# A change to a kernel

A Trainium2 kernel in Tile for eight cores. Each change is traced through the code before it is run; then its result is given, and at the end why.

## The inputs

From the reference program:

~~~python
D_MODEL = 2048
BATCH = 1
SEQ = 256
DEPTH = 2
ATTN_WIDTH = D_MODEL // 2
DIFF_HEAD_DIM = 64
DIFF_HEADS = ATTN_WIDTH // (2 * DIFF_HEAD_DIM)
S5_WIDTH = D_MODEL // 2
S5_GROUP = 16
S5_GROUPS = S5_WIDTH // S5_GROUP
S5_STATE = 64
IN_WIDTH = 3 * ATTN_WIDTH + S5_WIDTH
MIX_WIDTH = ATTN_WIDTH + S5_WIDTH
Q_BLOCK = 128
RWKV_HEAD = 64
RWKV_HEADS = D_MODEL // RWKV_HEAD
DECAY_LORA = 96
AAA_LORA = 96
GATE_LORA = 256
D_FF = -(-8 * D_MODEL // (3 * 256)) * 256
N_EVEN = (DEPTH + 1) // 2
N_ODD = DEPTH // 2
RMS_EPS = 1e-6
GN_EPS = 64e-5
F32 = jnp.float32
kernel_name = "hybrid_diffattn_s5_rwkv7_sandwich"
~~~

The reference program's inputs, by name, type and shape, before any split over the cores:

~~~text
x: bfloat16 [1, 256, 2048]
norm_gains: bfloat16 [2, 4, 2048]
ev_w_in: bfloat16 [1, 2048, 4096]
ev_lambda_qk: bfloat16 [1, 4, 64]
ev_attn_subln: bfloat16 [1, 128]
ev_s5_lambda_re: bfloat16 [1, 64, 64]
ev_s5_lambda_im: bfloat16 [1, 64, 64]
ev_s5_log_dt: bfloat16 [1, 64]
ev_s5_b_re: bfloat16 [1, 64, 64, 16]
ev_s5_b_im: bfloat16 [1, 64, 64, 16]
ev_s5_c_re: bfloat16 [1, 64, 16, 64]
ev_s5_c_im: bfloat16 [1, 64, 16, 64]
ev_s5_d: bfloat16 [1, 64, 16]
ev_s5_w_glu: bfloat16 [1, 1024, 1024]
ev_w_out: bfloat16 [1, 2048, 2048]
od_mu: bfloat16 [1, 6, 2048]
od_w_r: bfloat16 [1, 2048, 2048]
od_w_k: bfloat16 [1, 2048, 2048]
od_w_v: bfloat16 [1, 2048, 2048]
od_w0: bfloat16 [1, 2048]
od_w1: bfloat16 [1, 2048, 96]
od_w2: bfloat16 [1, 96, 2048]
od_a0: bfloat16 [1, 2048]
od_a1: bfloat16 [1, 2048, 96]
od_a2: bfloat16 [1, 96, 2048]
od_g1: bfloat16 [1, 2048, 256]
od_g2: bfloat16 [1, 256, 2048]
od_k_k: bfloat16 [1, 2048]
od_k_a: bfloat16 [1, 2048]
od_r_k: bfloat16 [1, 32, 64]
od_ln_w: bfloat16 [1, 2048]
od_ln_b: bfloat16 [1, 2048]
od_w_o: bfloat16 [1, 2048, 2048]
ffn_w_gate: bfloat16 [2, 2048, 5632]
ffn_w_up: bfloat16 [2, 2048, 5632]
ffn_w_down: bfloat16 [2, 5632, 2048]
~~~

## The kernel

This version passes the check below. Parts that the changes do not touch are left out, as marked.

~~~python
import math
import numpy as np
from concourse import mybir, bass
from concourse.kernels.custom_comms.mesh import tile_mesh_allgather_device, tile_mesh_alltoall_device
BF = mybir.dt.bfloat16
F32 = mybir.dt.float32
I32 = mybir.dt.int32
U8 = mybir.dt.uint8
ALU = mybir.AluOpType
AF = mybir.ActivationFunctionType
AX = mybir.AxisListType
G8 = [list(range(8))]
C8 = ("core_a", "core_b", "hbm")
NH = 1
TT = 32 // NH
D = 2048
NF = 16
DECAY = math.exp(-0.5)
CEN = DECAY * 64.0
MAGIC = 12582912.0
def input_shard_spec():
    return {
        "ev_s5_lambda_re": (None, C8, None),
        "ev_s5_lambda_im": (None, C8, None),
        "ev_s5_log_dt": (None, C8),
        "ev_s5_b_re": (None, C8, None, None),
        "ev_s5_b_im": (None, C8, None, None),
# ... lines 28 to 33 left out
        "od_w_v": (None, None, C8),
        "od_w0": (None, C8),
        "od_w2": (None, None, C8),
        "od_a0": (None, C8),
        "od_a2": (None, None, C8),
        "od_g2": (None, None, C8),
        "od_k_k": (None, C8),
        "od_k_a": (None, C8),
        "od_r_k": (None, C8, None),
        "od_ln_w": (None, C8),
        "od_ln_b": (None, C8),
        "od_w_o": (None, C8, None),
        "ffn_w_gate": (None, None, C8),
# ... lines 47 to 49 left out
def kernel(tc, ins, outs):
    nc = tc.nc
    V, S, P, T, SY = nc.vector, nc.scalar, nc.gpsimd, nc.tensor, nc.sync
    out = outs[0]
    pid_sp = SY.partition_id()
    pid_v = V.partition_id()
    wp_cm = tc.sbuf_pool(name="wp", bufs=1)
    wp = wp_cm.__enter__()
    ps_cm = tc.psum_pool(name="ps", bufs=8)
    ps = ps_cm.__enter__()
    cp_cm = tc.sbuf_pool(name="cp", bufs=1)
    cp = cp_cm.__enter__()
    mx_cm = tc.sbuf_pool(name="mx", bufs=1)
    mx = mx_cm.__enter__()
    def pst(shape, dt=F32):
        t = ps.tile([128, 512], F32, tag="ps", name="ps")
        v = t[:]
        if dt == BF:
            v = v.bitcast(BF)
        n = 1
        for s in shape[1:]:
            n *= s
        v = v[: shape[0], :n]
        if len(shape) == 3:
            v = v.rearrange("p (a b) -> p a b", a=shape[1])
        elif len(shape) == 4:
            v = v.rearrange("p (a b c) -> p a b c", a=shape[1], b=shape[2])
        return v
    def sb(shape, dt, name, pool=None, **kw):
        return (pool or wp).tile(shape, dt, name=name, **kw)
    def lastb(ap, n):
        return ap.unsqueeze(len(ap.shape)).to_broadcast([*ap.shape, n])
    def midb(ap, n, axis=1):
        shp = list(ap.shape)
        shp.insert(axis, n)
        return ap.unsqueeze(axis).to_broadcast(shp)
    x = ins["x"][0]
    xt = sb([128, 2, D], BF, "xt", mx, tag="xtc")
    for n in range(2):
        (SY if n == 0 else S).dma_start(out=xt[:, n, :], in_=x[128 * n:128 * (n + 1), :])
    gmat = sb([128, 128], BF, "gmat")
    SY.dma_start(out=gmat[:], in_=ins["norm_gains"].rearrange("l j (f p) -> (l j f) p", p=128))
    w_in = sb([128, NF, 4, 128], BF, "w_in", mx)
    wi = ins["ev_w_in"][0]
    for j in (3, 0, 1, 2):
        for q in range(4):
            SY.dma_start(
                out=w_in[:, 4 * q:4 * q + 4, j, :],
                in_=wi[512 * q:512 * (q + 1), bass.ds(pid_sp * 128 + 1024 * j, 128)].rearrange("(f p) c -> p f c", p=128),
            )
    vec = sb([24, 128], BF, "vec")
    for r0, ap in (
        (0, ins["ev_s5_lambda_re"].rearrange("o g p -> o (g p)")),
        (4, ins["ev_s5_lambda_im"].rearrange("o g p -> o (g p)")),
        (8, ins["ev_s5_d"].rearrange("o g p -> o (g p)")),
        (9, ins["ev_attn_subln"]),
        (10, ins["od_w0"]),
        (12, ins["od_a0"]),
        (14, ins["od_k_k"]),
        (16, ins["od_k_a"]),
        (18, ins["od_ln_w"]),
        (20, ins["od_ln_b"]),
        (22, ins["od_r_k"].rearrange("o g p -> o (g p)")),
    ):
        v = ap.rearrange("o (r q) -> (o r) q", q=128)
        S.dma_start(out=vec[r0:r0 + v.shape[0], :], in_=v)
    mumat = sb([96, 128], BF, "mumat")
    S.dma_start(out=mumat[:], in_=ins["od_mu"].rearrange("o j (f p) -> (o j f) p", p=128))
    ldt = sb([4, 2], BF, "ldt")
    S.dma_start(out=ldt[:], in_=ins["ev_s5_log_dt"].rearrange("o (i h) -> (o i) h", h=2))
    bsm = sb([128, 2, 4, 16], BF, "bsm")
    csm = sb([128, 2, 64], BF, "csm")
    for k, nm in enumerate(("re", "im")):
        S.dma_start(out=bsm[:, k], in_=ins["ev_s5_b_" + nm][0].rearrange("(i g) p h -> (g p) i h", g=2))
        S.dma_start(out=csm[:, k], in_=ins["ev_s5_c_" + nm][0].rearrange("g h p -> (g h) p"))
    lq = sb([128, 4, 64], BF, "lq")
    S.dma_start(out=lq[:], in_=ins["ev_lambda_qk"][0].partition_broadcast(128))
    slope_tab = nc.inline_tensor(
        np.repeat(np.exp2(-np.arange(1, 9, dtype=np.float32)), 128).reshape(8, 128).astype(np.float32), name="slope_tab")
    slope = sb([128, 1], F32, "slope")
    SY.dma_start(out=slope[:], in_=slope_tab[bass.ds(pid_sp, 1), :].rearrange("o (p u) -> (o p) u", u=1))
    w_glu = sb([128, 8, 128], BF, "w_glu", mx)
    SY.dma_start(out=w_glu[:], in_=ins["ev_s5_w_glu"][0].rearrange("(r p) c -> p r c", p=128))
    w_out = sb([128, 2, D], BF, "w_out", mx)
    for k in range(2):
        SY.dma_start(out=w_out[:, k, :], in_=ins["ev_w_out"][0][bass.ds(pid_sp * 128 + 1024 * k, 128), :])
    def load_ffn(l):
        gu, dn = [], []
        for q in range(4):
            t = sb([128, 4, 2, 704], BF, f"gu{q}", tag=f"gu{q}")
            for k, nm in enumerate(("ffn_w_gate", "ffn_w_up")):
                SY.dma_start(out=t[:, :, k, :], in_=ins[nm][l, 512 * q:512 * (q + 1), :].rearrange("(f p) c -> p f c", p=128))
            gu.append(t)
        for q in range(3):
            t = sb([128, 2, D], BF, f"dn{q}", tag=f"dn{q}")
            if q < 2:
                SY.dma_start(out=t[:], in_=ins["ffn_w_down"][l, 256 * q:256 * (q + 1), :].rearrange("(k p) c -> p k c", p=128))
            else:
                SY.dma_start(out=t[:, 0, :], in_=ins["ffn_w_down"][l, 512:640, :])
                SY.dma_start(out=t[:64, 1, :], in_=ins["ffn_w_down"][l, 640:704, :])
            dn.append(t)
        return gu, dn
    ffn0 = load_ffn(0)
    ident = sb([128, 128], BF, "ident")
    identf = sb([128, 128], F32, "identf")
    ones = sb([128, 128], BF, "ones")
    onesf = sb([128, 128], F32, "onesf")
    V.memset(identf[:], 1.0)
    P.affine_select(out=identf[:], in_=identf[:], pattern=[[-1, 128]], compare_op=ALU.is_equal, fill=0.0, base=0, channel_multiplier=1)
    V.tensor_copy(ident[:], identf[:])
    V.memset(ones[:], 1.0)
    V.memset(onesf[:], 1.0)
    bones = sb([128, 128], BF, "bones")
    V.memset(bones[:], 0.0)
    V.memset(bones[0:64, 0:64], 1.0)
    V.memset(bones[64:128, 64:128], 1.0)
    hpi = sb([128, 1], F32, "hpi")
    V.memset(hpi[:], math.pi / 2)
    eps = {}
    for k, v in (("rms", 1e-6), ("sub", 1e-5), ("gn", 64e-5)):
        eps[k] = sb([128, 1], F32, "eps_" + k)
        V.memset(eps[k][:], v)
    def rsqrt(o, i, scale, e):
        S.activation(o, i, AF.Sqrt, scale=scale, bias=eps[e][:])
        V.reciprocal(o, o)
    m256 = sb([128, 2, 128], BF, "m256")
    V.memset(m256[:], 1.0)
    P.affine_select(out=m256[:, 0, :], in_=m256[:, 0, :], pattern=[[1, 128]], compare_op=ALU.is_gt, fill=0.0, base=0, channel_multiplier=-1)
    P.affine_select(out=m256[:, 1, :], in_=m256[:, 1, :], pattern=[[1, 128]], compare_op=ALU.is_ge, fill=0.0, base=0, channel_multiplier=-1)
    lvT, lvN = [], []
    for b in (1, 2, 4, 8, 16, 32, 64):
        nb = 128 // (2 * b)
        mi = []
        for tr in range(2):
            mf = sb([128, 128], F32, "lvf", cp, tag="mg")
            V.memset(mf[:], 1.0)
            mv = mf[:].rearrange("p (g u c) -> p g u c", g=nb, u=2)
            keep = 1 - tr
            V.memset(mv[:, :, 1 - keep, :], 0.0)
            lo = 0 if keep == 1 else b
            m3 = mf[:].rearrange("p (g c) -> p g c", g=nb)
            P.affine_select(out=m3, in_=m3, pattern=[[-2 * b, nb], [0, 2 * b]], compare_op=ALU.is_ge, fill=0.0, base=-lo, channel_multiplier=1)
            P.affine_select(out=m3, in_=m3, pattern=[[2 * b, nb], [0, 2 * b]], compare_op=ALU.is_ge, fill=0.0, base=lo + b - 1, channel_multiplier=-1)
            mu8 = sb([128, 128], I32 if False else mybir.dt.uint16, f"lv{b}_{tr}")
            V.tensor_copy(mu8[:], mf[:])
            mi.append(mu8)
        lvT.append(mi[0])
        lvN.append(mi[1])
    gains = sb([128, 2, 4, NF], F32, "gains")
    p_ = pst([128, 128], BF)
    T.transpose(p_, gmat[:], ident[:])
    V.tensor_copy(gains[:].rearrange("p l j f -> p (l j f)"), p_)
    mu = sb([128, 6, NF], F32, "mu")
    p_ = pst([128, 96], BF)
    T.transpose(p_, mumat[:], ident[:96, :96])
    V.tensor_copy(mu[:].rearrange("p j f -> p (j f)"), p_)
    pv = sb([128, 24], F32, "pv")
    p_ = pst([128, 24], BF)
    T.transpose(p_, vec[:], ident[:24, :24])
    V.tensor_copy(pv[:], p_)
    ldtb = sb([4, 2, 64], BF, "ldtb")
    V.tensor_copy(ldtb[:], lastb(ldt[:], 64))
    dts = sb([128, 4], F32, "dts")
    p_ = pst([128, 4], BF)
    T.transpose(p_, ldtb[:].rearrange("a b c -> a (b c)"), ident[:4, :4])
    S.activation(dts[:], p_, AF.Exp)
    lprod = sb([128, 2, 64], F32, "lprod")
    lsum = sb([128, 2], F32, "lsum")
    lexp = sb([128, 2], F32, "lexp")
    nlam = sb([128, 1], F32, "nlam")
    lq4 = lq[:].rearrange("p (a b) d -> p a b d", b=2)
    V.tensor_mul(lprod[:], lq4[:, :, 0, :], lq4[:, :, 1, :])
    V.reduce_sum(lsum[:], lprod[:], axis=AX.X)
    S.activation(lexp[:], lsum[:], AF.Exp)
    V.tensor_sub(nlam[:], lexp[:, 1:2], lexp[:, 0:1])
    V.tensor_scalar_add(nlam[:], nlam[:], -0.2)
    subl = sb([128, 1], F32, "subl")
    V.tensor_scalar_mul(subl[:], pv[:, 9:10], 0.8)
    disti = sb([128, 2, 256], I32, "disti", mx, tag="pe")
    abias = sb([128, 2, 256], F32, "abias", mx)
    P.iota(disti[:], pattern=[[-128, 2], [1, 256]], base=0, channel_multiplier=-1)
    V.tensor_scalar(abias[:], disti[:], slope[:], None, op0=ALU.mult)
    P.affine_select(out=abias[:], in_=abias[:], pattern=[[128, 2], [-1, 256]], compare_op=ALU.is_ge, fill=-1e30, base=0, channel_multiplier=1)
    lr = sb([128, 4], F32, "lr")
    li = pv[:, 4:8]
    V.tensor_scalar_min(lr[:], pv[:, 0:4], -1e-4)
    mag = sb([128, 4], F32, "mag")
    tmp4 = sb([128, 4], F32, "tmp4")
    V.tensor_mul(tmp4[:], lr[:], dts[:])
    S.activation(mag[:], tmp4[:], AF.Exp)
    phr = sb([128, 4], F32, "phr")
    rnd4 = sb([128, 4], F32, "rnd4")
    V.tensor_mul(phr[:], li, dts[:])
    V.tensor_scalar_mul(phr[:], phr[:], 1.0 / (2 * math.pi))
    V.tensor_scalar(rnd4[:], phr[:], MAGIC, -MAGIC, op0=ALU.add, op1=ALU.add)
    V.tensor_sub(phr[:], phr[:], rnd4[:])
    tabs = sb([128, 2, 4, 256], BF, "tabs", mx)
    ioti = sb([128, 256], I32, "ioti", mx)
    iotf = sb([128, 256], F32, "iotf", mx)
    phs = sb([128, 4, 256], F32, "phs", mx, tag="phs")
    phr_r = sb([128, 4, 256], F32, "phr_r", mx, tag="phr")
    P.iota(ioti[:], pattern=[[1, 256]], base=0, channel_multiplier=0)
    V.tensor_copy(iotf[:], ioti[:])
    for i in range(4):
# ... lines 254 to 256 left out
    TWO_PI = 6.283185
    cs4 = sb([128, 2, 4], F32, "cs4")
    ab4 = sb([128, 4], F32, "ab4")
    S.activation(cs4[:, 1, :], phr[:], AF.Sin, scale=TWO_PI)
    S.activation(ab4[:], phr[:], AF.Abs)
    S.activation(cs4[:, 0, :], ab4[:], AF.Sin, scale=-TWO_PI, bias=hpi[:])
    S.activation(tabs[:, 1], phs[:], AF.Sin, scale=TWO_PI)
    S.activation(phr_r[:], phs[:], AF.Abs)
    S.activation(tabs[:, 0], phr_r[:], AF.Sin, scale=-TWO_PI, bias=hpi[:])
    abr = sb([128, 2, 4], F32, "abr")
    V.tensor_mul(abr[:], cs4[:], midb(mag[:], 2))
# ... lines 268 to 283 left out
    bt1 = sb([128, 4, 16], F32, "bt1")
    V.tensor_mul(bb[:, 0], bsm[:, 0], lastb(fre[:, 0], 16))
    V.tensor_mul(bt1[:], bsm[:, 1], lastb(fre[:, 1], 16))
    V.tensor_sub(bb[:, 0], bb[:, 0], bt1[:])
    V.tensor_mul(bb[:, 1], bsm[:, 1], lastb(fre[:, 0], 16))
    bt2 = sb([128, 4, 16], F32, "bt2")
    V.tensor_mul(bt2[:], bsm[:, 0], lastb(fre[:, 1], 16))
    V.tensor_add(bb[:, 1], bb[:, 1], bt2[:])
    BT = sb([128, 2, 4, 128], BF, "BT", mx)
    CT = sb([128, 3, 4, 128], BF, "CT", mx)
    for k in range(2):
        bd = sb([128, 4, 8, 16], BF, f"bd{k}", mx)
        V.memset(bd[:], 0.0)
        for i in range(4):
            for hh in range(2):
                V.tensor_copy(bd[64 * hh:64 * hh + 64, i, 2 * i + hh, :], bb[64 * hh:64 * hh + 64, k, i, :])
        p_ = pst([128, 4, 128], BF)
        for i in range(4):
            T.transpose(p_[:, i, :], bd[:, i].rearrange("p a b -> p (a b)"), ident[:])
        V.tensor_copy(BT[:, k], p_)
        cd = sb([128, 8, 64], BF, f"cd{k}", mx)
        V.tensor_copy(cd[:], midb(csm[:, k], 8))
        P.affine_select(out=cd[:], in_=cd[:], pattern=[[-16, 8], [0, 64]], compare_op=ALU.is_ge, fill=0.0, base=0, channel_multiplier=1)
        P.affine_select(out=cd[:], in_=cd[:], pattern=[[16, 8], [0, 64]], compare_op=ALU.is_ge, fill=0.0, base=15, channel_multiplier=-1)
        p_ = pst([128, 4, 128], BF)
        for i in range(4):
            T.transpose(p_[:, i, :], cd[:, 2 * i:2 * i + 2, :].rearrange("p a b -> p (a b)"), ident[:])
        if k == 0:
            V.tensor_copy(CT[:, 0], p_)
            V.tensor_scalar_mul(CT[:, 1], p_, -1.0)
        else:
            V.tensor_scalar_mul(CT[:, 2], p_, -1.0)
    ssq = sb([128, 2], F32, "ssq")
    junk = sb([128, D], BF, "junk", mx, tag="jnk")
    for n in range(2):
        S.activation(junk[:], xt[:, n, :], AF.Square, accum_out=ssq[:, n:n + 1])
    rstd_p = sb([128, 2], F32, "rstd_p")
    rsqrt(rstd_p[:], ssq[:], 1.0 / D, "rms")
    rbc = sb([128, 256], F32, "rbc", mx, tag="rbc")
    for n in range(2):
        dg = sb([128, 128], F32, f"dg{n}", mx)
        V.tensor_scalar(dg[:], identf[:], rstd_p[:, n:n + 1], None, op0=ALU.mult)
        p_ = pst([128, 128])
        T.matmul(p_, lhsT=onesf[:], rhs=dg[:], start=True, stop=True)
        V.tensor_copy(rbc[:, 128 * n:128 * n + 128], p_)
    xT = sb([128, NF, 256], BF, "xT", mx)
    for q in range(4):
        p_ = pst([128, 4, 256], BF)
        for k in range(4):
            f = 4 * q + k
            for n in range(2):
                T.transpose(p_[:, k, 128 * n:128 * n + 128], xt[:, n, 128 * f:128 * f + 128], ident[:])
        if q % 2:
            V.tensor_tensor(xT[:, 4 * q:4 * q + 4, :], p_, lastb(gains[:, 0, 0, 4 * q:4 * q + 4], 256), op=ALU.mult)
        else:
            for k in range(4):
                f = 4 * q + k
                S.activation(xT[:, f, :], p_[:, k, :], AF.Copy, scale=gains[:, 0, 0, f:f + 1])
    xo32 = sb([32, D], BF, "xo32", mx, tag="xo3")
    SY.dma_start(out=xo32[:], in_=x[bass.ds(pid_sp * 32, 32), :])
    xo = [sb([128, NF, TT], F32, f"xo{h}") for h in range(NH)]
    p_ = pst([128, NF, 32], BF)
    for f in range(NF):
        T.transpose(p_[:, f, :], xo32[:, 128 * f:128 * f + 128], ident[:32, :32])
    for h in range(NH):
        V.tensor_copy(xo[h][:], p_[:, :, TT * h:TT * h + TT])
    def proj(j):
        p = pst([128, 256])
        for f in range(NF):
            T.matmul(p, lhsT=w_in[:, f, j, :], rhs=xT[:, f, :], start=(f == 0), stop=(f == NF - 1))
        return p
    uT = sb([128, 256], BF, "uT", mx)
    qT = sb([128, 256], BF, "qT", mx)
    kT = sb([128, 256], BF, "kT", mx)
    va = sb([128, 2, 128], BF, "va", mx)
    V.tensor_mul(uT[:], proj(3), rbc[:])
    V.tensor_mul(qT[:], proj(0), rbc[:])
    V.tensor_mul(kT[:], proj(1), rbc[:])
    for n in range(2):
        p = pst([128, 128])
        for f in range(NF):
            T.matmul(p, lhsT=xT[:, f, 128 * n:128 * n + 128], rhs=w_in[:, f, 2, :], start=(f == 0), stop=(f == NF - 1))
        V.tensor_scalar(va[:, n, :], p, rstd_p[:, n:n + 1], None, op0=ALU.mult)
    zz = sb([128, 2, 4, 256], BF, "zz", mx, tag="phr")
    zin = sb([128, 2, 4, 256], BF, "zin", mx, tag="phs")
    xc = sb([128, 4, 4, 256], BF, "xc", mx, tag="xtc")
    py = pst([128, 256])
    for i in range(4):
        pb = pst([128, 2, 256])
        for k in range(2):
            T.matmul(pb[:, k, :], lhsT=BT[:, k, i, :], rhs=uT[:], start=True, stop=True)
        m = sb([128, 2, 2, 256], BF, "mrot", mx, bufs=2)
        V.tensor_tensor(m[:, 0], pb, midb(tabs[:, 0, i, :], 2), op=ALU.mult)
# ... lines 377 to 385 left out
    ysum = sb([128, 256], F32, "ysum", mx, tag="ysum")
    V.scalar_tensor_tensor(ysum[:], uT[:], pv[:, 8:9], py, op0=ALU.mult, op1=ALU.add)
    sc = sb([128, 2, 2, 256], F32, "sc", mx, tag="jnk")
    pe = sb([128, 2, 2, 256], BF, "pe", mx, tag="pe")
    mxv = sb([128, 2, 2], F32, "mxv", mx)
    sm = sb([128, 2, 2], F32, "sm", mx)
# ... lines 392 to 394 left out
    for t in range(2):
        kn = 128 * (t + 1)
        for j in range(2):
            p = pst([128, 256])
            T.matmul(p[:, :kn], lhsT=qT[64 * j:64 * j + 64, 128 * t:128 * t + 128], rhs=kT[64 * j:64 * j + 64, :kn], start=True, stop=True)
            V.scalar_tensor_tensor(sc[:, t, j, :kn], p[:, :kn], 0.125, abias[:, t, :kn], op0=ALU.mult, op1=ALU.add)
        V.tensor_reduce(mxv[:, t, :], sc[:, t, :, :kn], axis=AX.X, op=ALU.max, negate=True)
        for j in range(2):
            S.activation(pe[:, t, j, :kn], sc[:, t, j, :kn], AF.Exp, bias=mxv[:, t, j:j + 1], accum_out=sm[:, t, j:j + 1])
        V.reciprocal(rs[:, t, :], sm[:, t, :])
        V.tensor_mul(rs[:, t, 1:2], rs[:, t, 1:2], nlam[:])
        V.tensor_scalar(pe[:, t, 1, :kn], pe[:, t, 1, :kn], rs[:, t, 1:2], None, op0=ALU.mult)
        V.scalar_tensor_tensor(pc[:, t, :kn], pe[:, t, 0, :kn], rs[:, t, 0:1], pe[:, t, 1, :kn], op0=ALU.mult, op1=ALU.add)
    ppt = pst([128, 3, 128], BF)
    for n, (t, kb) in enumerate(((0, 0), (1, 0), (1, 1))):
        T.transpose(ppt[:, n, :], pc[:, t, 128 * kb:128 * kb + 128], ident[:])
    V.tensor_copy(pcT[:], ppt)
    pat = pst([128, 256])
    T.matmul(pat[:, 0:128], lhsT=va[:, 0, :], rhs=pcT[:, 0, :], start=True, stop=True)
    T.matmul(pat[:, 128:256], lhsT=va[:, 0, :], rhs=pcT[:, 1, :], start=True, stop=False)
    T.matmul(pat[:, 128:256], lhsT=va[:, 1, :], rhs=pcT[:, 2, :], start=False, stop=True)
    asq = sb([128, 256], BF, "asq", mx)
    S.activation(asq[:], pat, AF.Square)
    pss = pst([128, 256])
    T.matmul(pss, lhsT=ones[:], rhs=asq[:], start=True, stop=True)
    arp = sb([128, 256], F32, "arp", mx, tag="rbc")
    rsqrt(arp[:], pss, 1.0 / 128, "sub")
    mixT = sb([128, 2, 256], BF, "mixT", mx)
    V.scalar_tensor_tensor(mixT[:, 0, :], pat, subl[:], arp[:], op0=ALU.mult, op1=ALU.mult)
    yg = sb([128, 256], BF, "yg", mx)
    S.activation(yg[:], ysum[:], AF.Gelu_apprx_tanh)
    yall = sb([128, 8, 256], BF, "yall", mx, tag="xo3")
    tile_mesh_allgather_device(tc, yall[:], yg[:], "R p f -> S p R f", replica_groups=G8)
    pg = pst([128, 256])
    for r in range(8):
        T.matmul(pg, lhsT=w_glu[:, r, :], rhs=yall[:, r, :], start=(r == 0), stop=(r == 7))
    sg = sb([128, 256], F32, "sg", mx, tag="ysum")
    S.activation(sg[:], pg, AF.Tanh, scale=0.5)
    V.tensor_scalar(sg[:], sg[:], 0.5, 0.5, op0=ALU.mult, op1=ALU.add)
    V.tensor_mul(mixT[:, 1, :], sg[:], yg[:])
    def new_send():
        return [sb([128, 8, NF, TT], BF, f"snd{h}", cp, tag=f"snd{h}") for h in range(NH)]
    def mix_out(w, rhsT, snd):
        for f in range(NF):
            p = pst([128, 256])
            for k in range(2):
                T.matmul(p, lhsT=w[:, k, 128 * f:128 * f + 128], rhs=rhsT[:, k, :], start=(k == 0), stop=(k == 1))
            pv4 = p.rearrange("p (s h t) -> p s h t", s=8, h=NH)
            for h in range(NH):
                if (f + h) % 2:
                    V.tensor_copy(snd[h][:, :, f, :], pv4[:, :, h, :])
                else:
                    S.copy(snd[h][:, :, f, :], pv4[:, :, h, :])
    def rms(o, src, n, stag):
        sq = sb([128, NF, TT], BF, "sq", cp, bufs=NH)
        S.activation(sq[:], src, AF.Square)
        p = pst([128, TT])
        for f in range(NF):
            T.matmul(p, lhsT=ones[:], rhs=sq[:, f, :], start=(f == 0), stop=(f == NF - 1))
        rsqrt(o, p, 1.0 / D, "rms")
    def reduce_norm(snd_h, h, l, j, last=False):
        rcv = sb([128, 8, NF * TT], BF, f"rcv{h}", cp, tag=f"rcv{h}")
        tile_mesh_alltoall_device(tc, rcv[:], snd_h[:].rearrange("p s f t -> p s (f t)"), replica_groups=G8)
        pm = pst([128, NF, TT])
        pm2 = pm.rearrange("p f t -> p (f t)")
        for r in range(8):
            T.matmul(pm2, lhsT=ident[:], rhs=rcv[:, r, :], start=(r == 0), stop=(r == 7))
        mg = sb([128, NF, TT], F32, "mg", cp, bufs=NH)
        r1 = sb([128, TT], F32, "r1", cp, bufs=2)
        rms(r1[:], pm, 0, "a")
        V.tensor_tensor(mg[:], pm, lastb(gains[:, l, j, :], TT), op=ALU.mult)
        V.tensor_tensor(mg[:], mg[:], midb(r1[:], NF), op=ALU.mult)
        V.tensor_add(xo[h][:], xo[h][:], mg[:])
        if last:
            return None
        ln, jn = (l, 2) if j == 1 else (l + 1, 0)
        r2 = sb([128, TT], F32, "r2", cp, bufs=2)
        rms(r2[:], xo[h][:], 0, "b")
        xg = sb([128, NF, TT], F32, "xg", cp, bufs=NH)
        V.tensor_tensor(xg[:], xo[h][:], lastb(gains[:, ln, jn, :], TT), op=ALU.mult)
        ho = sb([128, NF, TT], BF, f"ho{h}", cp, tag=f"ho{h}")
        V.tensor_tensor(ho[:], xg[:], midb(r2[:], NF), op=ALU.mult)
        ha = sb([128, 8, NF, TT], BF, f"ha{h}", cp, tag=f"ha{h}")
        tile_mesh_allgather_device(
            tc, ha[:].rearrange("p r f t -> p r (f t)"), ho[:].rearrange("p f t -> p (f t)"), "R p f -> S p R f", replica_groups=G8)
        return ho, ha
    def ffn(w, ha, snd_h, h):
        gu, dn = w
        act = sb([128, 6, 8 * TT], BF, f"act{h}", cp, tag=f"act{h}")
        for m in range(6):
            mw = 128 if m < 5 else 64
            pp = []
            for k in range(2):
                p = pst([128, 8 * TT])
                for f in range(NF):
                    T.matmul(p[:mw], lhsT=gu[f // 4][:, f % 4, k, 128 * m:128 * m + mw], rhs=ha[:, :, f, :], start=(f == 0), stop=(f == NF - 1))
                pp.append(p)
            si = sb([128, 8 * TT], BF, "si", cp, bufs=2)
            S.activation(si[:mw], pp[0][:mw], AF.Silu)
            V.tensor_tensor(act[:mw, m, :], pp[1][:mw], si[:mw], op=ALU.mult)
        for f in range(NF):
            p = pst([128, 8 * TT])
            for m in range(6):
                mw = 128 if m < 5 else 64
                T.matmul(p, lhsT=dn[m // 2][:mw, m % 2, 128 * f:128 * f + 128], rhs=act[:mw, m, :], start=(m == 0), stop=(m == 5))
            pv3 = p.rearrange("p (s t) -> p s t", s=8)
            if f % 2:
                V.tensor_copy(snd_h[:, :, f, :], pv3)
            else:
                S.copy(snd_h[:, :, f, :], pv3)
    snd = new_send()
# ... lines 506 to 511 left out
    w_rkv = sb([128, NF, 3, 256], BF, "w_rkv", rkp)
    for j, nm in enumerate(("od_w_r", "od_w_k", "od_w_v")):
        SY.dma_start(out=w_rkv[:, :, j, :], in_=ins[nm][0].rearrange("(f p) c -> p f c", p=128))
    w_l1 = sb([128, NF, 448], BF, "w_l1", rkp)
    for c0, c1, nm in ((0, 96, "od_w1"), (96, 192, "od_a1"), (192, 448, "od_g1")):
        SY.dma_start(out=w_l1[:, :, c0:c1], in_=ins[nm][0].rearrange("(f p) c -> p f c", p=128))
    w_l2 = sb([128, 4, 256], BF, "w_l2", rkq)
    SY.dma_start(out=w_l2[:96, 0, :], in_=ins["od_w2"][0])
    SY.dma_start(out=w_l2[:96, 1, :], in_=ins["od_a2"][0])
    SY.dma_start(out=w_l2[:, 2:4, :], in_=ins["od_g2"][0].rearrange("(k p) c -> p k c", p=128))
    w_o = sb([128, 2, D], BF, "w_o", rkq)
    SY.dma_start(out=w_o[:], in_=ins["od_w_o"][0].rearrange("(k p) c -> p k c", p=128))
    hs = [reduce_norm(snd[h], h, 0, 1) for h in range(NH)]
    snd = new_send()
    for h in range(NH):
        ffn(ffn0, hs[h][1], snd[h], h)
    hs = [reduce_norm(snd[h], h, 0, 3) for h in range(NH)]
    ffn1 = load_ffn(1)
    w_mu = sb([128, NF, 3, 256], BF, "w_mu", rkp)
    for f in range(NF):
        for j, mj in enumerate((0, 2, 3)):
            V.tensor_scalar(w_mu[:, f, j, :], w_rkv[:, f, j, :], mu[:, mj, f:f + 1], None, op0=ALU.mult)
    xx = [sb([128, 8, NF, TT], BF, f"xx{h}", rkp) for h in range(NH)]
    for h in range(NH):
        ha = hs[h][1]
        V.tensor_sub(xx[h][:, :, :, 1:], ha[:, :, :, :TT - 1], ha[:, :, :, 1:])
        if h > 0:
            V.tensor_sub(xx[h][:, :, :, 0], hs[h - 1][1][:, :, :, TT - 1], ha[:, :, :, 0])
        else:
            V.tensor_sub(xx[h][:, 1:, :, 0], hs[NH - 1][1][:, :7, :, TT - 1], ha[:, 1:, :, 0])
            V.tensor_scalar_mul(xx[h][:, 0, :, 0], ha[:, 0, :, 0], -1.0)
    hid = sb([128, 4, 32], BF, "hid", rkp)
    V.memset(hid[:], 0.0)
    xm = sb([128, 3, NF, 32], BF, "xm", rkp)
    for h in range(NH):
        xxo = sb([128, NF, TT], BF, f"xxo{h}", rkp)
        V.tensor_copy(xxo[:], xx[h][:, bass.ds(pid_v, 1), :, :].rearrange("p o f t -> p (o f) t"))
        for n, mj in enumerate((1, 4, 5)):
            dst = xm[:, n, :, TT * h:TT * h + TT]
            V.tensor_tensor(dst, xxo[:], lastb(mu[:, mj, :], TT), op=ALU.mult)
            V.tensor_tensor(dst, dst, hs[h][0][:], op=ALU.add)
    for mt, (c0, cw, n) in enumerate(((0, 96, 0), (96, 96, 1), (192, 128, 2), (320, 128, 2))):
# ... lines 554 to 558 left out
        elif mt == 1:
            S.copy(hid[:cw, 1, :], p[:cw])
        else:
            st = sb([128, 32], F32, "st", rkp, bufs=2)
            S.activation(st[:], p, AF.Tanh, scale=0.5)
            V.tensor_scalar(hid[:, mt, :], st[:], 0.5, 0.5, op0=ALU.mult, op1=ALU.add)
    hall = sb([128, 8, 4, 32], BF, "hall", rkq)
    tile_mesh_allgather_device(tc, hall[:].rearrange("p r a t -> p r (a t)"), hid[:].rearrange("p a t -> p (a t)"), "R p f -> S p R f", replica_groups=G8)
    def rkv(j, ct):
        p = pst([128, 8, NH, TT])
        for h in range(NH):
            for f in range(NF):
                T.matmul(p[:, :, h, :], lhsT=w_rkv[:, f, j, 128 * ct:128 * ct + 128], rhs=hs[h][1][:, :, f, :], start=(f == 0), stop=False)
            for f in range(NF):
                T.matmul(p[:, :, h, :], lhsT=w_mu[:, f, j, 128 * ct:128 * ct + 128], rhs=xx[h][:, :, f, :], start=False, stop=(f == NF - 1))
        return p.rearrange("p r h t -> p (r h t)")
    rT = sb([128, 2, 256], BF, "rT", rkq)
    kTt = sb([128, 2, 256], BF, "kTt", rkq)
    vT = sb([128, 2, 256], BF, "vT", rkq)
    for j, dst in ((1, kTt), (0, rT), (2, vT)):
        for ct in range(2):
            p = rkv(j, ct)
            if ct:
                V.tensor_copy(dst[:, ct, :], p)
            else:
                S.copy(dst[:, ct, :], p)
    rkp_cm.__exit__(None, None, None)
# ... lines 586 to 589 left out
    omka = sb([128, 2], F32, "omka", rkq)
    V.tensor_scalar_mul(hw0[:], pv[:, 10:12], 0.5)
    V.tensor_scalar_mul(ha0[:], pv[:, 12:14], 0.5)
    V.tensor_scalar(omka[:], pv[:, 16:18], -1.0, 1.0, op0=ALU.mult, op1=ALU.add)
    lw = sb([128, 2, 256], F32, "lw", rk)
    aa = sb([128, 2, 256], F32, "aa", rk)
    gT = sb([128, 2, 256], BF, "gT", rk)
    for ct in range(2):
        cs = slice(128 * ct, 128 * ct + 128)
        p = pst([128, 256])
        T.matmul(p, lhsT=w_l2[:96, 0, cs], rhs=hall[:96, :, 0, :], start=True, stop=True)
        S.activation(lw[:, ct, :], p, AF.Tanh, scale=0.5, bias=hw0[:, ct:ct + 1])
        p = pst([128, 256])
        T.matmul(p, lhsT=w_l2[:96, 1, cs], rhs=hall[:96, :, 1, :], start=True, stop=True)
        S.activation(aa[:, ct, :], p, AF.Tanh, scale=0.5, bias=ha0[:, ct:ct + 1])
        p = pst([128, 256])
        for k in range(2):
# ... lines 607 to 610 left out
    L = sb([128, 2, 256], F32, "L", rk)
    for ct in range(2):
        for n in range(2):
            sl = slice(128 * n, 128 * n + 128)
            V.tensor_tensor_scan(L[:, ct, sl], onesf[:], lw[:, ct, sl], CEN, op0=ALU.mult, op1=ALU.add)
    Lp = sb([128, 2, 256], F32, "Lp", rk)
    V.tensor_sub(Lp[:], L[:], lw[:])
    Ep = sb([128, 2, 256], F32, "Ep", rk)
    Em = sb([128, 2, 256], F32, "Em", rk)
    Epp = sb([128, 2, 256], F32, "Epp", rk)
    S.activation(Em[:], L[:], AF.Exp, scale=-1.0)
    S.activation(Epp[:], Lp[:], AF.Exp)
    S.activation(Ep[:], L[:], AF.Exp)
# ... lines 624 to 633 left out
    T.matmul(p, lhsT=bones[:], rhs=ksq[:].rearrange("p a b -> p (a b)"), start=True, stop=True)
# ... lines 635 to 659 left out
    T.matmul(p, lhsT=bones[:], rhs=rkk[:].rearrange("p a b -> p (a b)"), start=True, stop=True)
# ... lines 661 to 689 left out
        T.matmul(p2, lhsT=arT[hp, ct, n, 0, :], rhs=bnT[hp, ct, tk], start=True, stop=True)
# ... lines 691 to 693 left out
    for lv in range(1, 7):
# ... lines 695 to 755 left out
    T.matmul(pm_, lhsT=bones[:], rhs=fl(yb), start=True, stop=True)
# ... lines 757 to 761 left out
    T.matmul(pv_, lhsT=bones[:], rhs=fl3(ysq), start=True, stop=True)
# ... lines 763 to 776 left out
    obuf = nc.dram_tensor("obuf", [8, 32, D], BF)
# ... lines 778 to 788 left out
        SY.dma_start(out=out[0].rearrange("(r t) c -> r t c", r=8)[:, TT * h:TT * h + TT, :], in_=obuf[:, TT * h:TT * h + TT, :])
# ... lines 790 to 792 left out
~~~

## The check

Each version is built for the chip and then run in the instruction-level simulator with its race detector on. The run must end, and the outputs must be finite and agree with the reference within bounds. A version can fail by a data race, a semaphore race, a deadlock, NaN or inf, wrong values, a read of memory that it has not written, or a refusal by the build. The simulator fills memory that was never written with NaN and refuses most reads of bytes that still belong to an earlier tile. Tile gives a tile its slot at its first write; tiles of one tag take their slots in the order in which the code first writes them, while other ready work may be reordered; a deadlock over slots is found when the kernel is built.

## Change 1, to the kernel above

~~~diff
--- before.py
+++ after.py
@@ -88,7 +88,7 @@
     for n in range(2):
         (SY if n == 0 else S).dma_start(out=xt[:, n, :], in_=x[128 * n:128 * (n + 1), :])
     gmat = sb([128, 128], BF, "gmat")
-    SY.dma_start(out=gmat[:], in_=ins["norm_gains"].rearrange("l j (f p) -> (l j f) p", p=128))
+    S.dma_start(out=gmat[:], in_=ins["norm_gains"].rearrange("l j (f p) -> (l j f) p", p=128))
     w_in = sb([128, NF, 4, 128], BF, "w_in", mx)
     wi = ins["ev_w_in"][0]
     for j in (3, 0, 1, 2):
@@ -97,37 +97,30 @@
                 out=w_in[:, 4 * q:4 * q + 4, j, :],
                 in_=wi[512 * q:512 * (q + 1), bass.ds(pid_sp * 128 + 1024 * j, 128)].rearrange("(f p) c -> p f c", p=128),
             )
-    vec = sb([24, 128], BF, "vec")
+    vec = sb([10, 128], BF, "vec")
     for r0, ap in (
         (0, ins["ev_s5_lambda_re"].rearrange("o g p -> o (g p)")),
         (4, ins["ev_s5_lambda_im"].rearrange("o g p -> o (g p)")),
         (8, ins["ev_s5_d"].rearrange("o g p -> o (g p)")),
         (9, ins["ev_attn_subln"]),
-        (10, ins["od_w0"]),
-        (12, ins["od_a0"]),
-        (14, ins["od_k_k"]),
-        (16, ins["od_k_a"]),
-        (18, ins["od_ln_w"]),
-        (20, ins["od_ln_b"]),
-        (22, ins["od_r_k"].rearrange("o g p -> o (g p)")),
     ):
         v = ap.rearrange("o (r q) -> (o r) q", q=128)
-        S.dma_start(out=vec[r0:r0 + v.shape[0], :], in_=v)
-    mumat = sb([96, 128], BF, "mumat")
-    S.dma_start(out=mumat[:], in_=ins["od_mu"].rearrange("o j (f p) -> (o j f) p", p=128))
+        P.dma_start(out=vec[r0:r0 + v.shape[0], :], in_=v)
     ldt = sb([4, 2], BF, "ldt")
-    S.dma_start(out=ldt[:], in_=ins["ev_s5_log_dt"].rearrange("o (i h) -> (o i) h", h=2))
+    P.dma_start(out=ldt[:], in_=ins["ev_s5_log_dt"].rearrange("o (i h) -> (o i) h", h=2))
     bsm = sb([128, 2, 4, 16], BF, "bsm")
     csm = sb([128, 2, 64], BF, "csm")
     for k, nm in enumerate(("re", "im")):
-        S.dma_start(out=bsm[:, k], in_=ins["ev_s5_b_" + nm][0].rearrange("(i g) p h -> (g p) i h", g=2))
-        S.dma_start(out=csm[:, k], in_=ins["ev_s5_c_" + nm][0].rearrange("g h p -> (g h) p"))
+        P.dma_start(out=bsm[:, k], in_=ins["ev_s5_b_" + nm][0].rearrange("(i g) p h -> (g p) i h", g=2))
+        P.dma_start(out=csm[:, k], in_=ins["ev_s5_c_" + nm][0].rearrange("g h p -> (g h) p"))
     lq = sb([128, 4, 64], BF, "lq")
-    S.dma_start(out=lq[:], in_=ins["ev_lambda_qk"][0].partition_broadcast(128))
+    P.dma_start(out=lq[:], in_=ins["ev_lambda_qk"][0].partition_broadcast(128))
     slope_tab = nc.inline_tensor(
         np.repeat(np.exp2(-np.arange(1, 9, dtype=np.float32)), 128).reshape(8, 128).astype(np.float32), name="slope_tab")
     slope = sb([128, 1], F32, "slope")
     SY.dma_start(out=slope[:], in_=slope_tab[bass.ds(pid_sp, 1), :].rearrange("o (p u) -> (o p) u", u=1))
+    xo32 = sb([32, D], BF, "xo32", mx, tag="xo3")
+    SY.dma_start(out=xo32[:], in_=x[bass.ds(pid_sp * 32, 32), :])
     w_glu = sb([128, 8, 128], BF, "w_glu", mx)
     SY.dma_start(out=w_glu[:], in_=ins["ev_s5_w_glu"][0].rearrange("(r p) c -> p r c", p=128))
     w_out = sb([128, 2, D], BF, "w_out", mx)
@@ -149,6 +142,20 @@
                 SY.dma_start(out=t[:64, 1, :], in_=ins["ffn_w_down"][l, 640:704, :])
             dn.append(t)
         return gu, dn
+    vecr = sb([14, 128], BF, "vecr")
+    for r0, ap in (
+        (0, ins["od_w0"]),
+        (2, ins["od_a0"]),
+        (4, ins["od_k_k"]),
+        (6, ins["od_k_a"]),
+        (8, ins["od_ln_w"]),
+        (10, ins["od_ln_b"]),
+        (12, ins["od_r_k"].rearrange("o g p -> o (g p)")),
+    ):
+        v = ap.rearrange("o (r q) -> (o r) q", q=128)
+        SY.dma_start(out=vecr[r0:r0 + v.shape[0], :], in_=v)
+    mumat = sb([96, 128], BF, "mumat")
+    SY.dma_start(out=mumat[:], in_=ins["od_mu"].rearrange("o j (f p) -> (o j f) p", p=128))
     ffn0 = load_ffn(0)
     ident = sb([128, 128], BF, "ident")
     identf = sb([128, 128], F32, "identf")
@@ -172,64 +179,46 @@
     def rsqrt(o, i, scale, e):
         S.activation(o, i, AF.Sqrt, scale=scale, bias=eps[e][:])
         V.reciprocal(o, o)
-    m256 = sb([128, 2, 128], BF, "m256")
-    V.memset(m256[:], 1.0)
-    P.affine_select(out=m256[:, 0, :], in_=m256[:, 0, :], pattern=[[1, 128]], compare_op=ALU.is_gt, fill=0.0, base=0, channel_multiplier=-1)
-    P.affine_select(out=m256[:, 1, :], in_=m256[:, 1, :], pattern=[[1, 128]], compare_op=ALU.is_ge, fill=0.0, base=0, channel_multiplier=-1)
-    lvT, lvN = [], []
-    for b in (1, 2, 4, 8, 16, 32, 64):
-        nb = 128 // (2 * b)
-        mi = []
-        for tr in range(2):
-            mf = sb([128, 128], F32, "lvf", cp, tag="mg")
-            V.memset(mf[:], 1.0)
-            mv = mf[:].rearrange("p (g u c) -> p g u c", g=nb, u=2)
-            keep = 1 - tr
-            V.memset(mv[:, :, 1 - keep, :], 0.0)
-            lo = 0 if keep == 1 else b
-            m3 = mf[:].rearrange("p (g c) -> p g c", g=nb)
-            P.affine_select(out=m3, in_=m3, pattern=[[-2 * b, nb], [0, 2 * b]], compare_op=ALU.is_ge, fill=0.0, base=-lo, channel_multiplier=1)
-            P.affine_select(out=m3, in_=m3, pattern=[[2 * b, nb], [0, 2 * b]], compare_op=ALU.is_ge, fill=0.0, base=lo + b - 1, channel_multiplier=-1)
-            mu8 = sb([128, 128], I32 if False else mybir.dt.uint16, f"lv{b}_{tr}")
-            V.tensor_copy(mu8[:], mf[:])
-            mi.append(mu8)
-        lvT.append(mi[0])
-        lvN.append(mi[1])
     gains = sb([128, 2, 4, NF], F32, "gains")
     p_ = pst([128, 128], BF)
     T.transpose(p_, gmat[:], ident[:])
     V.tensor_copy(gains[:].rearrange("p l j f -> p (l j f)"), p_)
-    mu = sb([128, 6, NF], F32, "mu")
-    p_ = pst([128, 96], BF)
-    T.transpose(p_, mumat[:], ident[:96, :96])
-    V.tensor_copy(mu[:].rearrange("p j f -> p (j f)"), p_)
+    ssq = sb([128, 2], F32, "ssq")
+    junk = sb([128, D], BF, "junk", mx, tag="jnk")
+    for n in range(2):
+        S.activation(junk[:], xt[:, n, :], AF.Square, accum_out=ssq[:, n:n + 1])
+    rstd_p = sb([128, 2], F32, "rstd_p")
+    rsqrt(rstd_p[:], ssq[:], 1.0 / D, "rms")
+    rbc = sb([128, 256], F32, "rbc", mx, tag="rbc")
+    for n in range(2):
+        dg = sb([128, 128], F32, f"dg{n}", mx)
+        V.tensor_scalar(dg[:], identf[:], rstd_p[:, n:n + 1], None, op0=ALU.mult)
+        p_ = pst([128, 128])
+        T.matmul(p_, lhsT=onesf[:], rhs=dg[:], start=True, stop=True)
+        V.tensor_copy(rbc[:, 128 * n:128 * n + 128], p_)
+    xT = sb([128, NF, 256], BF, "xT", mx)
+    for q in range(4):
+        p_ = pst([128, 4, 256], BF)
+        for k in range(4):
+            f = 4 * q + k
+            for n in range(2):
+                T.transpose(p_[:, k, 128 * n:128 * n + 128], xt[:, n, 128 * f:128 * f + 128], ident[:])
+        if q % 2:
+            V.tensor_tensor(xT[:, 4 * q:4 * q + 4, :], p_, lastb(gains[:, 0, 0, 4 * q:4 * q + 4], 256), op=ALU.mult)
+        else:
+            for k in range(4):
+                f = 4 * q + k
+                S.activation(xT[:, f, :], p_[:, k, :], AF.Copy, scale=gains[:, 0, 0, f:f + 1])
     pv = sb([128, 24], F32, "pv")
-    p_ = pst([128, 24], BF)
-    T.transpose(p_, vec[:], ident[:24, :24])
-    V.tensor_copy(pv[:], p_)
+    p_ = pst([128, 10], BF)
+    T.transpose(p_, vec[:], ident[:10, :10])
+    V.tensor_copy(pv[:, :10], p_)
     ldtb = sb([4, 2, 64], BF, "ldtb")
     V.tensor_copy(ldtb[:], lastb(ldt[:], 64))
     dts = sb([128, 4], F32, "dts")
     p_ = pst([128, 4], BF)
     T.transpose(p_, ldtb[:].rearrange("a b c -> a (b c)"), ident[:4, :4])
     S.activation(dts[:], p_, AF.Exp)
-    lprod = sb([128, 2, 64], F32, "lprod")
-    lsum = sb([128, 2], F32, "lsum")
-    lexp = sb([128, 2], F32, "lexp")
-    nlam = sb([128, 1], F32, "nlam")
-    lq4 = lq[:].rearrange("p (a b) d -> p a b d", b=2)
-    V.tensor_mul(lprod[:], lq4[:, :, 0, :], lq4[:, :, 1, :])
-    V.reduce_sum(lsum[:], lprod[:], axis=AX.X)
-    S.activation(lexp[:], lsum[:], AF.Exp)
-    V.tensor_sub(nlam[:], lexp[:, 1:2], lexp[:, 0:1])
-    V.tensor_scalar_add(nlam[:], nlam[:], -0.2)
-    subl = sb([128, 1], F32, "subl")
-    V.tensor_scalar_mul(subl[:], pv[:, 9:10], 0.8)
-    disti = sb([128, 2, 256], I32, "disti", mx, tag="pe")
-    abias = sb([128, 2, 256], F32, "abias", mx)
-    P.iota(disti[:], pattern=[[-128, 2], [1, 256]], base=0, channel_multiplier=-1)
-    V.tensor_scalar(abias[:], disti[:], slope[:], None, op0=ALU.mult)
-    P.affine_select(out=abias[:], in_=abias[:], pattern=[[128, 2], [-1, 256]], compare_op=ALU.is_ge, fill=-1e30, base=0, channel_multiplier=1)
     lr = sb([128, 4], F32, "lr")
     li = pv[:, 4:8]
     V.tensor_scalar_min(lr[:], pv[:, 0:4], -1e-4)
@@ -313,40 +302,23 @@
             V.tensor_scalar_mul(CT[:, 1], p_, -1.0)
         else:
             V.tensor_scalar_mul(CT[:, 2], p_, -1.0)
-    ssq = sb([128, 2], F32, "ssq")
-    junk = sb([128, D], BF, "junk", mx, tag="jnk")
-    for n in range(2):
-        S.activation(junk[:], xt[:, n, :], AF.Square, accum_out=ssq[:, n:n + 1])
-    rstd_p = sb([128, 2], F32, "rstd_p")
-    rsqrt(rstd_p[:], ssq[:], 1.0 / D, "rms")
-    rbc = sb([128, 256], F32, "rbc", mx, tag="rbc")
-    for n in range(2):
-        dg = sb([128, 128], F32, f"dg{n}", mx)
-        V.tensor_scalar(dg[:], identf[:], rstd_p[:, n:n + 1], None, op0=ALU.mult)
-        p_ = pst([128, 128])
-        T.matmul(p_, lhsT=onesf[:], rhs=dg[:], start=True, stop=True)
-        V.tensor_copy(rbc[:, 128 * n:128 * n + 128], p_)
-    xT = sb([128, NF, 256], BF, "xT", mx)
-    for q in range(4):
-        p_ = pst([128, 4, 256], BF)
-        for k in range(4):
-            f = 4 * q + k
-            for n in range(2):
-                T.transpose(p_[:, k, 128 * n:128 * n + 128], xt[:, n, 128 * f:128 * f + 128], ident[:])
-        if q % 2:
-            V.tensor_tensor(xT[:, 4 * q:4 * q + 4, :], p_, lastb(gains[:, 0, 0, 4 * q:4 * q + 4], 256), op=ALU.mult)
-        else:
-            for k in range(4):
-                f = 4 * q + k
-                S.activation(xT[:, f, :], p_[:, k, :], AF.Copy, scale=gains[:, 0, 0, f:f + 1])
-    xo32 = sb([32, D], BF, "xo32", mx, tag="xo3")
-    SY.dma_start(out=xo32[:], in_=x[bass.ds(pid_sp * 32, 32), :])
-    xo = [sb([128, NF, TT], F32, f"xo{h}") for h in range(NH)]
-    p_ = pst([128, NF, 32], BF)
-    for f in range(NF):
-        T.transpose(p_[:, f, :], xo32[:, 128 * f:128 * f + 128], ident[:32, :32])
-    for h in range(NH):
-        V.tensor_copy(xo[h][:], p_[:, :, TT * h:TT * h + TT])
+    lprod = sb([128, 2, 64], F32, "lprod")
+    lsum = sb([128, 2], F32, "lsum")
+    lexp = sb([128, 2], F32, "lexp")
+    nlam = sb([128, 1], F32, "nlam")
+    lq4 = lq[:].rearrange("p (a b) d -> p a b d", b=2)
+    V.tensor_mul(lprod[:], lq4[:, :, 0, :], lq4[:, :, 1, :])
+    V.reduce_sum(lsum[:], lprod[:], axis=AX.X)
+    S.activation(lexp[:], lsum[:], AF.Exp)
+    V.tensor_sub(nlam[:], lexp[:, 1:2], lexp[:, 0:1])
+    V.tensor_scalar_add(nlam[:], nlam[:], -0.2)
+    subl = sb([128, 1], F32, "subl")
+    V.tensor_scalar_mul(subl[:], pv[:, 9:10], 0.8)
+    disti = sb([128, 2, 256], I32, "disti", mx, tag="pe")
+    abias = sb([128, 2, 256], F32, "abias", mx)
+    P.iota(disti[:], pattern=[[-128, 2], [1, 256]], base=0, channel_multiplier=-1)
+    V.tensor_scalar(abias[:], disti[:], slope[:], None, op0=ALU.mult)
+    P.affine_select(out=abias[:], in_=abias[:], pattern=[[128, 2], [-1, 256]], compare_op=ALU.is_ge, fill=-1e30, base=0, channel_multiplier=1)
     def proj(j):
         p = pst([128, 256])
         for f in range(NF):
@@ -432,6 +404,12 @@
     S.activation(sg[:], pg, AF.Tanh, scale=0.5)
     V.tensor_scalar(sg[:], sg[:], 0.5, 0.5, op0=ALU.mult, op1=ALU.add)
     V.tensor_mul(mixT[:, 1, :], sg[:], yg[:])
+    xo = [sb([128, NF, TT], F32, f"xo{h}") for h in range(NH)]
+    p_ = pst([128, NF, 32], BF)
+    for f in range(NF):
+        T.transpose(p_[:, f, :], xo32[:, 128 * f:128 * f + 128], ident[:32, :32])
+    for h in range(NH):
+        V.tensor_copy(xo[h][:], p_[:, :, TT * h:TT * h + TT])
     def new_send():
         return [sb([128, 8, NF, TT], BF, f"snd{h}", cp, tag=f"snd{h}") for h in range(NH)]
     def mix_out(w, rhsT, snd):
@@ -527,6 +505,36 @@
         ffn(ffn0, hs[h][1], snd[h], h)
     hs = [reduce_norm(snd[h], h, 0, 3) for h in range(NH)]
     ffn1 = load_ffn(1)
+    mu = sb([128, 6, NF], F32, "mu")
+    p_ = pst([128, 96], BF)
+    T.transpose(p_, mumat[:], ident[:96, :96])
+    V.tensor_copy(mu[:].rearrange("p j f -> p (j f)"), p_)
+    p_ = pst([128, 14], BF)
+    T.transpose(p_, vecr[:], ident[:14, :14])
+    V.tensor_copy(pv[:, 10:24], p_)
+    m256 = sb([128, 2, 128], BF, "m256")
+    V.memset(m256[:], 1.0)
+    P.affine_select(out=m256[:, 0, :], in_=m256[:, 0, :], pattern=[[1, 128]], compare_op=ALU.is_gt, fill=0.0, base=0, channel_multiplier=-1)
+    P.affine_select(out=m256[:, 1, :], in_=m256[:, 1, :], pattern=[[1, 128]], compare_op=ALU.is_ge, fill=0.0, base=0, channel_multiplier=-1)
+    lvT, lvN = [], []
+    for b in (1, 2, 4, 8, 16, 32, 64):
+        nb = 128 // (2 * b)
+        mi = []
+        for tr in range(2):
+            mf = sb([128, 128], F32, "lvf", cp, tag="mg")
+            V.memset(mf[:], 1.0)
+            mv = mf[:].rearrange("p (g u c) -> p g u c", g=nb, u=2)
+            keep = 1 - tr
+            V.memset(mv[:, :, 1 - keep, :], 0.0)
+            lo = 0 if keep == 1 else b
+            m3 = mf[:].rearrange("p (g c) -> p g c", g=nb)
+            P.affine_select(out=m3, in_=m3, pattern=[[-2 * b, nb], [0, 2 * b]], compare_op=ALU.is_ge, fill=0.0, base=-lo, channel_multiplier=1)
+            P.affine_select(out=m3, in_=m3, pattern=[[2 * b, nb], [0, 2 * b]], compare_op=ALU.is_ge, fill=0.0, base=lo + b - 1, channel_multiplier=-1)
+            mu8 = sb([128, 128], I32 if False else mybir.dt.uint16, f"lv{b}_{tr}")
+            V.tensor_copy(mu8[:], mf[:])
+            mi.append(mu8)
+        lvT.append(mi[0])
+        lvN.append(mi[1])
     w_mu = sb([128, NF, 3, 256], BF, "w_mu", rkp)
     for f in range(NF):
         for j, mj in enumerate((0, 2, 3)):
~~~

### Trace

1. The hunks, in order.
- gmat load moves from the S queue to the P queue's neighbour S: `SY.dma_start(out=gmat...` becomes `S.dma_start(out=gmat...`.
- `vec` shrinks from [24,128] to [10,128]; rows 10 to 23 leave; the loads of vec, ldt, bsm, csm, lq go from S to P (GpSimd).
- `xo32` (pool mx, tag "xo3") and its load move up, before `w_glu`.
- New `vecr` [14,128] and `mumat` are loaded on SY before `load_ffn(0)`.
- m256, lvT/lvN, mu move to after `ffn1 = load_ffn(1)`; the ssq/junk/rbc/xT block moves up before pv; `pv[:, :10]` is written early; lprod to abias move later.
- xo is built after `mixT[:, 1, :]`.
- `pv[:, 10:24]` is written after `load_ffn(1)`.

2. Tag "xo3". Its tiles are `xo32` and `yall`, in a bufs=1 pool. Before: xo32 written, read by 16 transposes, then yall written by the allgather. After: the xo32 load is still first. But its readers, `T.transpose(p_[:, f, :], xo32[:, 128 * f:128 * f + 128], ident[:32, :32])`, now stand after `tile_mesh_allgather_device(tc, yall[:], ...)`, the glu matmuls and mixT. Is there a cycle? yall's first write needs xo32's slot, which is released only once all accessors of xo32 are done, and those are 16 transposes written later in the code.

3. Do those transposes depend on yall? Their inputs are xo32 and ident; their output is a "ps" slot (bufs=8). The code language gives a release that depends on all accessors, so the transposes must run before yall's first write. By data they may: nothing in them reads yall. What binds them is the ps tag, whose tiles are first written in code order. In the code, `pg = pst([128, 256])` is allocated before the xo `p_`, and pg is first written by `T.matmul(pg, lhsT=w_glu[:, r, :], rhs=yall[:, r, :], ...)`.

4. The chain, link by link. pg's first write needs yall (r = 0 reads `yall[:, 0, :]`). yall's first write needs xo32 released. xo32's release needs the 16 transposes into the later `p_`. That `p_` is of tag "ps", and tiles of one tag are first written in code order, so its first transpose comes after pg's first matmul. pg's first matmul waits for yall. The chain closes: pg → yall → xo32 release → xo `p_` → pg.

5. Could any link be loose? First, is yall in the same slot as xo32? `yall = sb([128, 8, 256], BF, "yall", mx, tag="xo3")` and `xo32 = sb([32, D], BF, "xo32", mx, tag="xo3")`; mx is `tc.sbuf_pool(name="mx", bufs=1)`, and neither call passes bufs. One slot, so yall must wait. Second, does free space among the eight PSUM slots help? The order of first writes holds whether or not a slot is free, so eight bufs do not let the xo `p_` overtake pg. Third, might pg be first written by something else? The only writes to pg are the eight matmuls with yall as rhs, r = 0 first with `start=(r == 0)`. Fourth, does the allgather write yall before the glu matmul? It does, since the matmuls read what it delivers; the allgather's destination is `yall[:]`.

6. Would the release be placed differently, so that yall simply overwrites xo32? That would be a read of another tile's data by the transposes. The slot rule instead makes yall wait for xo32's accessors, all of which are known when scheduling is done on leaving the context. So the wait has no end, and the slot deadlock is met when the kernel is built.

7. Other tags with moved tiles. "jnk": junk then sc; junk is still written first and its readers (none beyond the writes) precede sc. "rbc": rbc is written early, last read by `V.tensor_mul(kT[:], proj(1), rbc[:])`, then arp; unchanged order. "pe": disti written by iota, read for abias, before `pe`; fine. "xtc": xt's last readers are the transposes before xc; they now come earlier. "phs"/"phr" are untouched.

8. "mg" in cp. Tiles lvf (14 of them) now come between the `reduce_norm(.., 0, 3)` mg and the later ones. Each mg is last read by `V.tensor_add(xo[h][:], xo[h][:], mg[:])`, and each lvf by `V.tensor_copy(mu8[:], mf[:])` before the next. The mg call passes `bufs=NH` = 1, as the pool has. No cycle there.

9. Who writes pv before its reads? Columns 0 to 9 come from `V.tensor_copy(pv[:, :10], p_)`, with vec of 10 rows transposed by `ident[:10, :10]`. Early readers use 0:4, 4:8, 8:9 and 9:10, all inside. Columns 10 to 23: vecr rows 0, 2, 4, 6, 8, 10, 12 map to 10, 12, 14, 16, 18, 20, 22, the old places; printed readers `pv[:, 10:12]`, `pv[:, 12:14]`, `pv[:, 16:18]` come after the new copy. mu is first read at w_mu, after its copy. m256, lvT and lvN have no printed reader before their new place. Lines 506 to 511 are left out, but stand before the moved block; they cannot be checked.

10. The P-queue DMAs. bsm, csm, lq and vec copy bf16 to bf16 with no cast, so either queue type is legal, and destinations are SBUF. `vec[r0:...]` rows are at arbitrary start partitions only for DMA. The transposes `vecr` and `mumat` read from partition 0. No fault.

11. `rsqrt` and eps are defined before the moved ssq block, gains too; identf and onesf likewise. `lq` and `slope` are loaded before their moved readers. `xo` is first read in reduce_norm, after its new place.

12. Weighing. The only fault found is the slot cycle of steps 2 to 6: yall needs xo32's slot, xo32's readers write a "ps" tile behind pg, and pg reads yall. It holds on every schedule, since it rests on the order of first writes of tag "ps" and on one slot of "xo3". The forecast is a deadlock found at the build.

Verdict before the run: it deadlocks (chance of passing: 5 in 100).

### Result

The version deadlocked.

~~~text
concourse.bass_interp.DeadlockException: Deadlock detected!
Tile yall_634 (needed by I-637, InstRemoteDMABroadcastHostgenTriggerAnt from custom_comms/mesh.py::135) is waiting for a slot of tag 'xo3' of pool 'mx' (bufs=1); all of that tag's slots are held by xo32_149.
Tile gu0_1262 (needed by I-1263, InstDMACopy from kernel.py::134) is waiting for a slot of tag 'gu0' (without tag= or offset=, a tile's tag is its name) of pool 'wp' (bufs=1); all of that tag's slots are held by gu0_166.
Tile gu1_1265 (needed by I-1266, InstDMACopy from kernel.py::134) is waiting for a slot of tag 'gu1' (without tag= or offset=, a tile's tag is its name) of pool 'wp' (bufs=1); all of that tag's slots are held by gu1_169.
Tile gu2_1268 (needed by I-1269, InstDMACopy from kernel.py::134) is waiting for a slot of tag 'gu2' (without tag= or offset=, a tile's tag is its name) of pool 'wp' (bufs=1); all of that tag's slots are held by gu2_172.
Tile gu3_1271 (needed by I-1272, InstDMACopy from kernel.py::134) is waiting for a slot of tag 'gu3' (without tag= or offset=, a tile's tag is its name) of pool 'wp' (bufs=1); all of that tag's slots are held by gu3_175.
Tile dn0_1274 (needed by I-1275, InstDMACopy from kernel.py::139) is waiting for a slot of tag 'dn0' (without tag= or offset=, a tile's tag is its name) of pool 'wp' (bufs=1); all of that tag's slots are held by dn0_178.
Tile dn1_1276 (needed by I-1277, InstDMACopy from kernel.py::139) is waiting for a slot of tag 'dn1' (without tag= or offset=, a tile's tag is its name) of pool 'wp' (bufs=1); all of that tag's slots are held by dn1_180.
Tile dn2_1278 (needed by I-1279, InstDMACopy from kernel.py::141) is waiting for a slot of tag 'dn2' (without tag= or offset=, a tile's tag is its name) of pool 'wp' (bufs=1); all of that tag's slots are held by dn2_182.
If the tiles on a line above must be live at the same time, raise bufs= for their tag or give some of them another tag.
[cut]
~~~

## Trying a fix

Step 4 found it: `yall_634`, wanted by I-637, waits for the one 'xo3' slot held by `xo32_149`. The gu and dn lines follow behind it. The xo transposes must precede the allgather; placed there, they need neither another tag nor more space.

~~~diff
--- before.py
+++ after.py
@@ -396,4 +396,10 @@
     yg = sb([128, 256], BF, "yg", mx)
     S.activation(yg[:], ysum[:], AF.Gelu_apprx_tanh)
+    xo = [sb([128, NF, TT], F32, f"xo{h}") for h in range(NH)]
+    p_ = pst([128, NF, 32], BF)
+    for f in range(NF):
+        T.transpose(p_[:, f, :], xo32[:, 128 * f:128 * f + 128], ident[:32, :32])
+    for h in range(NH):
+        V.tensor_copy(xo[h][:], p_[:, :, TT * h:TT * h + TT])
     yall = sb([128, 8, 256], BF, "yall", mx, tag="xo3")
     tile_mesh_allgather_device(tc, yall[:], yg[:], "R p f -> S p R f", replica_groups=G8)
@@ -405,10 +411,4 @@
     V.tensor_scalar(sg[:], sg[:], 0.5, 0.5, op0=ALU.mult, op1=ALU.add)
     V.tensor_mul(mixT[:, 1, :], sg[:], yg[:])
-    xo = [sb([128, NF, TT], F32, f"xo{h}") for h in range(NH)]
-    p_ = pst([128, NF, 32], BF)
-    for f in range(NF):
-        T.transpose(p_[:, f, :], xo32[:, 128 * f:128 * f + 128], ident[:32, :32])
-    for h in range(NH):
-        V.tensor_copy(xo[h][:], p_[:, :, TT * h:TT * h + TT])
     def new_send():
         return [sb([128, 8, NF, TT], BF, f"snd{h}", cp, tag=f"snd{h}") for h in range(NH)]
~~~

The 16 transposes now write their "ps" tile before `pg`, so `xo32` can be released before the allgather writes `yall`. No tile is added and no count changes. The remaining risk is a second fault behind the first one: the moved mask tiles share tag "mg", and the lines left out around 506 to 511 cannot be checked. A pass is likely. Chance of passing: 88 in 100.

The patched version passed the check.

The run confirms that the slot wait is gone and that no second fault that the check can find hid behind it; the patched version was not run on a chip. The patch cures the fault. It gives up part of the deferral: the `xo` block now stands before the gather and the glu step. "must precede the allgather" is stricter than the cause as a rule for the order of the code: by the stated rules the block has to be written before `pg`, and only while `yall` and `xo32` share the slot. A tag of its own for `yall` would be another place to mend, if the memory has room for it; neither variant was run.

## Why change 1 failed

The deciding rule is that tiles of one tag are first written in the order of the code, whether or not a slot is free. It comes from the stated check; the printed part of the message names only the slot and not the link through "ps". The patch moves the block ahead of both the gather and `pg`, so its pass does not show that link by itself; the code does. Before the change, the code wrote the readers of `xo32` ahead of both the gather and `pg`, so the slot could be freed in time.

On a chip. The build stops while the instructions are being ordered, so no program exists and nothing reaches a chip.

The trace in hindsight. The forecast was right, and by the true cause; steps 2 to 5 decide it, and they hold. Step 1 has a false detail: "gmat load moves from the S queue to the P queue's neighbour S"; the diff moves it from `SY` to `S`. Step 9 left lines 506 to 511 open; the patched version passes with the moved block in its new place, so nothing there broke the check.

To carry over. When a change moves the readers of a tile below the first write of a later tile that needs its slot, check whether those readers also queue, through another tag's first-write order, behind something that needs the second tile.
